# A change to a kernel

A Trainium2 kernel in Tile for eight cores. Each change is traced through the code before it is run; then its result is given, and at the end why.

## The inputs

From the reference program:

~~~python
D_MODEL = 1024
BATCH = 1
SEQ = 256
DEPTH = 2
N_HEADS = 16
HEAD_DIM = D_MODEL // N_HEADS
D_FF = 4 * D_MODEL
N_MIXERS = 2
N_A_LAYERS = (DEPTH + 1) // 2
N_B_LAYERS = DEPTH // 2
NUM_BUCKETS = 32
MAX_DISTANCE = 128
MOBA_BLOCK = 256
MOBA_TOPK = 3
MOBA_Q_CHUNK = 64
DSA_Q_LORA = 256
DSA_KV_LORA = 256
IDX_HEADS = 8
IDX_DIM = 64
DSA_TOPK_MAX = 256
DSA_Q_CHUNK = 128
DSA_IN_DIM = DSA_Q_LORA + DSA_KV_LORA + IDX_DIM + IDX_HEADS
EPS = 1e-6
NEG = -1e30
kernel_name = "hybrid_moba_dsa_decoder"
_drawn_inputs = setup_float32
def setup_float32(seed: int = 0) -> dict:
    key = jax.random.key(0)
    ks = jax.random.split(key, 20)
    D, H, Dh = D_MODEL, N_HEADS, HEAD_DIM
    nrm = lambda k, shape, s: jax.random.normal(k, shape, jnp.float32) * s
    gain = lambda k, shape: 1.0 + 0.05 * jax.random.normal(k, shape, jnp.float32)
    return {
        "x": nrm(ks[0], (BATCH, SEQ, D), 1.0),
        "rel_bias": nrm(ks[1], (NUM_BUCKETS, H), 0.2),
        "ln_attn": gain(ks[2], (DEPTH, D)),
        "ln_mlp": gain(ks[3], (DEPTH, D)),
        "moba_w_qkv": nrm(ks[4], (N_A_LAYERS, D, 3 * D), D ** -0.5),
        "moba_w_o": nrm(ks[5], (N_A_LAYERS, D, D), D ** -0.5),
        "dsa_w_in": nrm(ks[6], (N_B_LAYERS, D, DSA_IN_DIM), D ** -0.5),
        "dsa_g_q": gain(ks[7], (N_B_LAYERS, DSA_Q_LORA)),
        "dsa_g_kv": gain(ks[8], (N_B_LAYERS, DSA_KV_LORA)),
        "dsa_w_uq": nrm(ks[9], (N_B_LAYERS, DSA_Q_LORA, H * Dh), DSA_Q_LORA ** -0.5),
        "dsa_w_qi": nrm(ks[10], (N_B_LAYERS, DSA_Q_LORA, IDX_HEADS * IDX_DIM), DSA_Q_LORA ** -0.5),
        "dsa_w_uk": nrm(ks[11], (N_B_LAYERS, H, Dh, DSA_KV_LORA), DSA_KV_LORA ** -0.5),
        "dsa_w_uv": nrm(ks[12], (N_B_LAYERS, H, DSA_KV_LORA, Dh), DSA_KV_LORA ** -0.5),
        "dsa_w_o": nrm(ks[13], (N_B_LAYERS, H * Dh, D), (H * Dh) ** -0.5),
        "mlp_w_up": nrm(ks[14], (DEPTH, D, D_FF), D ** -0.5),
        "mlp_w_down": nrm(ks[15], (DEPTH, D_FF, D), 0.5 * D_FF ** -0.5),
        "final_norm": gain(ks[16], (D,)),
    }
def setup_float32(seed=0):
    import zlib
    import numpy as np
    out = dict(_drawn_inputs(seed))
    spreads = {}
    factors = {'dsa_g_kv': 3.604}
    for name, (base, spread) in spreads.items():
        noise = np.random.default_rng([zlib.crc32(name.encode()), seed]).standard_normal(out[name].shape)
        drawn = base * np.exp(spread * noise) if base else spread * noise
        out[name] = __import__('jax').numpy.asarray(drawn.astype(out[name].dtype))
    for name, factor in factors.items():
        out[name] = (out[name] * factor).astype(out[name].dtype)
    return out
def setup_inputs():
    return {k: jnp.asarray(v).astype(jnp.bfloat16) for k, v in setup_float32(0).items()}
~~~

## The kernel

This version passes the check below. Parts that the changes do not touch are left out, as marked.

~~~python
import math
import ml_dtypes
import numpy as np
import concourse.bass as bass
from concourse import mybir
BF = mybir.dt.bfloat16
F32 = mybir.dt.float32
A = mybir.AluOpType
AF = mybir.ActivationFunctionType
AX = mybir.AxisListType.X
ALL8 = ("core_a", "core_b", "hbm")
G = [list(range(8))]
NEG = -1e30
EPS = 1e-6
def input_shard_spec():
    return {
        "moba_w_o": (None, None, ALL8),
        "mlp_w_up": (None, None, ALL8),
        "mlp_w_down": (None, ALL8, None),
    }
def _consts():
    eye = np.eye(128, dtype=np.float32)
    j128 = eye[::-1]
    j1 = np.zeros((128, 128), np.float32)
    for half in range(2):
# ... lines 26 to 29 left out
    rep[:32] = np.tile(np.eye(32, dtype=np.float32), (1, 4))
# ... lines 31 to 50 left out
def kernel(tc, ins, outs):
    nc = tc.nc
    E = mybir.EngineType
    with tc.manual_schedule(engines={E.PE, E.Activation, E.DVE}):
        _kernel(tc, nc, ins, outs[0])
def _kernel(tc, nc, ins, out):
# ... lines 57 to 62 left out
    tdram = nc.dram_tensor("bias_scratch", [16, 512], BF)
    tdram2 = nc.dram_tensor("bias_own", [2, 384], BF)
    mm = nc.tensor.matmul
    V, S, PL = nc.vector, nc.scalar, nc.gpsimd
    H2 = range(2)
    with tc.sbuf_pool(name="sb", bufs=1) as pool, tc.sbuf_pool(name="wk", bufs=2) as wk, \
            tc.psum_pool(name="ps", bufs=7) as pp:
        def ps(shape=(128, 512), dt=F32):
            return pp.tile(list(shape), dt, name="ps", tag="ps")
        def T(shape, dt, name, tag=None):
            return pool.tile(list(shape), dt, name=name, tag=tag or name)
        def W(shape, dt, name, bufs=2):
            return wk.tile(list(shape), dt, name=name, tag=name, bufs=bufs)
        def after(load, gate):
            tc.add_manual_dep(
                load.ins, gate.ins.name,
                mybir.DependencyInfo(mybir.DependencyClass.Sync, mybir.DependencyReason.DATA), reason="load order")
        def sync_load(o, i, gate=None):
            d_ = nc.sync.dma_start(out=o, in_=i)
            if gate is not None:
                after(d_, gate)
        zb = T([128, 512], BF, "zb")
        V.memset(zb[:], 0.0)
        pdum = pp.tile([128, 512], F32, name="pdum", tag="pdum", bufs=1)
        def keep_warm(n):
            for _ in range(n):
                mm(pdum[:], zb[:, 0:128], zb[:], start=True, stop=True)
        warm = T([128, 2], F32, "warm")
        V.memset(warm[:], 0.0)
        S.activation(warm[:, 1:2], warm[:, 0:1], AF.Exp)
        xt = [T([128, 1024], BF, f"xt{t}") for t in H2]
        sync_load(xt[0][:], x[0, 0:128, :])
        eyes = T([128, 256], BF, "eyes")
        sync_load(eyes[:], eyes_d[:])
        ident, j128 = eyes[:, 0:128], eyes[:, 128:256]
        rb = T([33, 16], BF, "rb")
        V.memset(rb[32:33], 1.0)
        nc.scalar.dma_start(out=rb[0:32], in_=ins["rel_bias"][:, :])
        oh = T([33, 512], BF, "oh")
        nc.scalar.dma_start(out=oh[:], in_=oh_d[:])
        gl = T([42, 128], BF, "gl")
        nc.scalar.dma_start(out=gl[0:16], in_=ins["ln_attn"][:, :].rearrange("l (k p) -> (l k) p", p=128))
        sync_load(xt[1][:], x[0, 128:256, :])
        pid = nc.sync.partition_id()
        pidv = nc.vector.partition_id()
        wqkv = [T([128, 8, 128], BF, f"wqkv{b}") for b in range(3)]
        def load_qkv(b, gate=None):
            sync_load(wqkv[b][:], ins["moba_w_qkv"][0][:, bass.ds(pid * 128 + b * 1024, 128)]
                      .rearrange("(k p) c -> p k c", p=128), gate)
        onesf = T([128, 128], F32, "onesf")
        V.memset(onesf[:], 1.0)
        mhalf = T([128, 2], F32, "mhalf")
        V.memset(mhalf[:], -0.5)
        epst = T([128, 1], F32, "epst")
        V.memset(epst[:], EPS)
        identf = T([128, 128], F32, "identf")
        V.tensor_copy(identf[:], ident)
        def rsqrt(dst, src):
            n, w = src.shape
            PL.tensor_tensor(dst, src, mhalf[0:n, 0:w], op=A.pow)
        rs = T([128, 2], F32, "rs")
        ss = T([128, 4], F32, "ss")
        pgl, ptb = ps([128, 42], BF), ps([2, 384])
        xp = [[ps([128, 8 // n, 128], BF) for _ in range(n)] for n in (4, 2)]
        gT = T([128, 42], F32, "gT")
        def transpose_x(t):
            for k in range(8):
                nc.tensor.transpose(xp[t][k % len(xp[t])][:, k // len(xp[t])], xt[t][:, k * 128:(k + 1) * 128], ident)
        def square_x(t):
            junk = W([128, 1024], BF, "junk", 1)
            S.activation(junk[:], xt[t][:], AF.Square, accum_out=ss[:, t:t + 1])
        def mean_x(t):
            V.tensor_scalar(ss[:, 2 + t:3 + t], ss[:, t:t + 1], 1.0 / 1024, EPS, op0=A.mult, op1=A.add)
            rsqrt(rs[:, t:t + 1], ss[:, 2 + t:3 + t])
        xT = [[(T([128, 128], BF, f"xh{t}{k}"), T([128, 128], BF, f"xl{t}{k}")) for k in range(8)] for t in H2]
        def split_hi(t, k):
            S.activation(xT[t][k][0][:], xp[t][k % len(xp[t])][:, k // len(xp[t])], AF.Copy, scale=gT[:, k:k + 1])
        def split_lo(t, k):
            V.scalar_tensor_tensor(xT[t][k][1][:], xp[t][k % len(xp[t])][:, k // len(xp[t])], gT[:, k:k + 1], xT[t][k][0][:],
                                   op0=A.mult, op1=A.subtract)
        QT, KT, Vv = [None] * 2, [None] * 2, [None] * 2
        rbc, rd = [None] * 2, [None] * 2
        def row_scale_v(t):
            rd[t] = W([128, 128], F32, "rd")
            V.tensor_scalar(rd[t][:], identf[:], rs[:, t:t + 1], None, op0=A.mult)
        prow = [None] * 2
        def row_scale_mm(t):
            mm(prow[t][:], onesf[:], rd[t][:], start=True, stop=True)
        def row_scale_copy(t):
            rbc[t] = T([128, 128], F32, f"rbc{t}")
            S.copy(rbc[t][:], prow[t][:])
        def project(b, t):
            p = ps([128, 128])
            for k in range(8):
                for e in H2:
                    if b < 2:
                        mm(p[:], wqkv[b][:, k], xT[t][k][e][:], start=k + e == 0, stop=k + e == 8)
                    else:
                        mm(p[:], xT[t][k][e][:], wqkv[2][:, k], start=k + e == 0, stop=k + e == 8)
            return p
        def finish(b, t, p):
            v = T([128, 128], F32, f"qkv{b}{t}")
            if b == 0:
                V.scalar_tensor_tensor(v[:], p[:], 0.125, rbc[t][:], op0=A.mult, op1=A.mult)
                QT[t] = v
            elif b == 1:
                V.tensor_tensor(v[:], p[:], rbc[t][:], op=A.mult)
                KT[t] = v
            else:
                S.activation(v[:], p[:], AF.Copy, scale=rs[:, t:t + 1])
                Vv[t] = v
# ... lines 174 to 190 left out
        def sm_max(t, h, pS):
            nk = 128 * (t + 1)
            V.reduce_max(nms[t][:, h:h + 1], pS[h][:, :nk], axis=AX, negate=True)
        def sm_exp(t, h, pS):
            nk = 128 * (t + 1)
            S.activation(Ps[t][h][:, :nk], pS[h][:, :nk], AF.Exp, bias=nms[t][:, h:h + 1],
                         accum_out=nms[t][:, 2 + h:3 + h])
        def sm_norm(t, h):
            nk = 128 * (t + 1)
            V.reciprocal(nms[t][:, 4 + h:5 + h], nms[t][:, 2 + h:3 + h])
            V.tensor_scalar(Ps[t][h][:, :nk], Ps[t][h][:, :nk], nms[t][:, 4 + h:5 + h], None, op0=A.mult)
        def transpose_p(t):
            for h in H2:
                p = ps([128, 2, 128])
                for kt in range(t + 1):
                    nc.tensor.transpose(p[:, kt], Ps[t][h][:, kt * 128:(kt + 1) * 128], identf[:])
                if h:
                    S.copy(PTs[t][:, h, :t + 1], p[:, :t + 1])
                else:
                    V.tensor_copy(PTs[t][:, h, :t + 1], p[:, :t + 1])
        oTa = []
        def attend(t):
            po = ps([128, 128])
            for h in H2:
                hs = slice(h * 64, h * 64 + 64)
                for kt in range(t + 1):
                    mm(po[hs], Vv[kt][:, hs], PTs[t][:, h, kt], start=kt == 0, stop=kt == t)
            oT = T([128, 2, 128], BF, f"oT{t}")
            S.copy(oT[:, 0], po[:])
            V.tensor_tensor(oT[:, 1], po[:], oT[:, 0], op=A.subtract)
            oa = T([128, 8, 2, 128], BF, f"oTa{t}")
            with tc.collective(replica_groups=G, shared_outs=[oa[:]], sems=1, stream=f"half{t}") as cc:
                inc = cc.remote_dma_broadcast_einops(oa[:], oT[:], remote_sem=cc.sems[0],
                                                     repeat="R p e f -> S p R e f")
                cc.wait_inc(cc.sems[0], inc, acquire=[oa[:]])
            oTa.append(oa)
        keep_warm(3)
        square_x(0)
        transpose_x(0)
        load_qkv(0)
        load_qkv(1)
        rb2 = T([33, 2], BF, "rb2")
        V.tensor_copy(rb2[:], rb[:, bass.ds(pidv * 2, 2)])
        mm(ptb[:], rb2[:], oh[:, 0:384], start=True, stop=True)
        nc.tensor.transpose(pgl[:, 0:16], gl[0:16], ident[0:16, 0:16])
        mean_x(0)
        V.tensor_copy(gT[:, 0:16], pgl[:, 0:16])
        tb2 = T([2, 384], BF, "tb2")
        tcopy = V.tensor_copy(tb2[:], ptb[:])
        nc.sync.dma_start(out=tdram2[:, :], in_=tb2[:])
        transpose_x(1)
        load_qkv(2, tcopy)
        for h in H2:
            s_ = tdram2[h:h + 1, 0:256].copy()
            s_ = bass.AP(tensor=s_.tensor, offset=s_.offset, ap=[[1, 128], [1, 256]])
            nc.sync.dma_start(out=strip[:, h], in_=s_)
        xo = T([128, 2, 128], BF, "xo")
        sync_load(xo[:], x[0][:, bass.ds(pid * 128, 128)].rearrange("(t p) c -> p t c", p=128), tcopy)
        wo1 = T([128, 8, 128], BF, "wo1")
        sync_load(wo1[:], ins["moba_w_o"][0].rearrange("(k p) c -> p k c", p=128), tcopy)
        sync_load(gl[16:32], ins["ln_mlp"][:, :].rearrange("l (k p) -> (l k) p", p=128), tcopy)
        sync_load(gl[32:40], ins["final_norm"][:].rearrange("(k p) -> k p", p=128), tcopy)
        sync_load(gl[40:42], ins["dsa_g_q"][0].rearrange("(k p) -> k p", p=128), tcopy)
        wup = [T([128, 8, 512], BF, f"wup{l}") for l in H2]
        wdn = [T([128, 4, 1024], BF, f"wdn{l}") for l in H2]
        def load_up(l, gate):
            for k in range(4):
                sync_load(wup[l][:, 2 * k:2 * k + 2], ins["mlp_w_up"][l][256 * k:256 * (k + 1), :]
                          .rearrange("(k p) c -> p k c", p=128), gate)
        def load_down(l, gate, js=range(4)):
            for j in js:
                sync_load(wdn[l][:, j], ins["mlp_w_down"][l][128 * j:128 * (j + 1), :], gate)
# ... lines 263 to 265 left out
            split_lo(0, k)
            if k == 1:
                row_scale_v(0)
                row_scale_mm(0)
            if k == 5:
                row_scale_copy(0)
        keep_warm(2)
        p = project(0, 0)
        square_x(1)
        finish(0, 0, p)
        split_hi(1, 0)
        split_hi(1, 1)
        split_lo(1, 0)
# ... lines 279 to 288 left out
        pS, _ = scores(0)
# ... lines 290 to 322 left out
            sm_max(1, h, pS)
            sm_exp(1, h, pS)
        load_up(0, tcopy)
        load_down(0, tcopy, (0, 1))
        load_down(0, s1_mm, (2, 3))
        sm_norm(1, 0)
        sm_norm(1, 1)
        def split_x(src, gcol, i, t):
            xs = T([128, 2, 128], BF, f"xs{i}{t}")
            S.activation(xs[:, 0], src, AF.Copy, scale=gcol)
            V.scalar_tensor_tensor(xs[:, 1], src, gcol, xs[:, 0], op0=A.mult, op1=A.subtract)
            return xs
        def gather_x(xs, i, t):
            xa = T([128, 8, 2, 128], BF, f"xa{i}{t}")
            with tc.collective(replica_groups=G, shared_outs=[xa[:]], sems=1, stream=f"half{t}") as cc:
                inc = cc.remote_dma_broadcast_einops(xa[:], xs[:], remote_sem=cc.sems[0], repeat="R p e f -> S p R e f")
                cc.wait_inc(cc.sems[0], inc, acquire=[xa[:]])
            return xa
        def sum_x(xT_, i, t):
            sq = W([128, 128], F32, "sq")
            S.activation(sq[:], xT_, AF.Square)
            p = ps([1, 128])
            mm(p[:], onesf[:, 0:1], sq[:], start=True, stop=True)
            s1 = T([1, 128], F32, f"s1{i}{t}")
            S.copy(s1[:], p[:])
            s8 = T([8, 128], F32, f"s8{i}{t}")
            so = [s8[:]]
            xw = None
            if i:
                xw = T([128, 8, 16], F32, f"xw{t}")
                so.append(xw[:])
            with tc.collective(replica_groups=G, shared_outs=so, sems=len(so), stream=f"sums{t}") as cc:
                inc2 = cc.remote_dma_broadcast_einops(s8[:], s1[:], remote_sem=cc.sems[0], repeat="R p f -> S (R p) f")
                if i:
                    inc3 = cc.remote_dma_broadcast_einops(
                        xw[:], xT_.rearrange("p (s t) -> p s t", s=8), remote_sem=cc.sems[1],
                        rearrange="R p S t -> S p R t")
                cc.wait_inc(cc.sems[0], inc2, acquire=[s8[:]])
                if i:
                    cc.wait_inc(cc.sems[1], inc3, acquire=[xw[:]])
            return s8, xw
        x1a, s81 = [None] * 2, [None] * 2
        pa = [T([128, 9, 128], F32, f"pa{t}") for t in H2]
        def out_proj(t):
            p = ps([128, 128])
            mm(p[:], xo[:, t], ident, start=True, stop=False)
            for k in range(8):
                for e in H2:
                    mm(p[:], wo1[:, k], oTa[t][:, k, e], start=False, stop=k + e == 8)
            xs = split_x(p[:], gown[:, 0:1], 0, t)
            V.tensor_copy(pa[t][:, 8], p[:])
            x1a[t] = gather_x(xs, 0, t)
        out_proj(0)
        transpose_p(1)
        attend(1)
        s81[0], _ = sum_x(pa[0][:, 8], 0, 0)
        keep_warm(3)
        hT = []
        r2bc = []
        def up0(t, j2):
            p = ps([128, 2, 128])
            for j in H2:
                for k in range(8):
                    for e in H2:
                        c0 = (2 * j2 + j) * 128
                        last = mm(p[:, j], wup[0][:, k, c0:c0 + 128], x1a[t][:, k, e],
                                  start=k + e == 0, stop=k + e == 8)
            js = slice(2 * j2, 2 * j2 + 2)
            hh = hT[t]
            r = W([128, 2, 128], F32, "r")
            S.activation(r[:], p[:], AF.Relu)
            S.activation(hh[:, js, 0], r[:], AF.Square)
            r2 = W([128, 2, 128], F32, "r2")
            V.tensor_tensor(r2[:], r[:], r[:], op=A.mult)
            V.tensor_tensor(hh[:, js, 1], r2[:], hh[:, js, 0], op=A.subtract)
            return last
        def norm2(t):
            p = ps([128, 128])
            mm(p[:], onesf[0:8, :], s81[t][:], start=True, stop=True)
            v = T([128, 128], F32, f"r2bc{t}")
            V.tensor_scalar(v[:], p[:], 1.0 / 1024, EPS, op0=A.mult, op1=A.add)
            V.reciprocal(v[:], v[:])
            r2bc.append(v)
        for t in H2:
            hT.append(T([128, 4, 2, 128], BF, f"hT{t}"))
        gate1a = up0(0, 0)
        out_proj(1)
        x3p = T([128, 2, 2, 8, 64], BF, "x3p", tag="oTa0")
        V.memset(x3p[:].rearrange("p e t m n -> p (e t m n)"), 0.0)
        gate1 = up0(0, 1)
        s81[1], _ = sum_x(pa[1][:, 8], 0, 1)
        win = T([128, 8, 584], BF, "win")
        for k in range(4):
            sync_load(win[:, 2 * k:2 * k + 2], ins["dsa_w_in"][0][256 * k:256 * (k + 1), :]
                      .rearrange("(k p) c -> p k c", p=128), gate1)
        cp = T([128, 576], BF, "cp")
        j1, rep, blk = cp[:, 0:128], cp[0:32, 128:256], cp[0:64, 256:320]
# ... lines 420 to 426 left out
        gk = T([128, 2], BF, "gk")
        sync_load(gk[:], ins["dsa_g_kv"][0].rearrange("(p b) -> p b", b=2), gate1)
        wuq = T([128, 2, 1024], BF, "wuq")
        for c in H2:
            sync_load(wuq[:, c], ins["dsa_w_uq"][0][128 * c:128 * (c + 1), :], gate1)
        wuk = T([128, 8, 256], BF, "wuk")
        for c in H2:
            sync_load(wuk[:, 4 * c:4 * c + 4], ins["dsa_w_uk"][0][8 * c:8 * c + 8]
                      .rearrange("(j a) d c -> (a d) j c", a=2), gate1)
        norm2(0)
        up0(1, 0)
        p = ps([16, 512])
        mm(p[:], rb[:], oh[:], start=True, stop=True)
        tb = T([16, 512], BF, "tb")
        V.tensor_copy(tb[:], p[:])
        nc.sync.dma_start(out=tdram[:, :], in_=tb[:])
        b1 = T([128, 4, 256], BF, "b1")
        for half in H2:
            for g in range(4):
                s_ = tdram[4 * g:4 * g + 1, bass.ds(240 - 128 * half - pid * 16, 256)].copy()
                s_ = bass.AP(tensor=s_.tensor, offset=s_.offset, ap=[[512, 4], [1, 16], [1, 256]])
                nc.sync.dma_start(out=b1[half * 64:(half + 1) * 64, g], in_=s_)
        up0(1, 1)
        norm2(1)
        def down0(t, n):
            p = ps([128, 2, 128])
            for m2 in H2:
                m = 2 * n + m2
                for j in range(4):
                    for e in H2:
                        last = mm(p[:, m2], wdn[0][:, j, m * 128:(m + 1) * 128], hT[t][:, j, e],
                                  start=j + e == 0, stop=j + e == 4)
            V.tensor_tensor(prs[t][:, 2 * n:2 * n + 2], p[:],
                            r2bc[t][:].unsqueeze(1).broadcast_to((128, 2, 128)), op=A.mult)
            return last
        def exchange0(t):
            q = pa[t]
            with tc.collective(replica_groups=G, shared_outs=[q[:, 0:8]], sems=1, stream=f"half{t}") as cc:
                inc = cc.remote_dma_broadcast_einops(q[:, 0:8], prs[t][:], remote_sem=cc.sems[0],
                                                     rearrange="R p S f -> S p R f")
                cc.wait_inc(cc.sems[0], inc, acquire=[q[:, 0:8]])
        prs = [T([128, 8, 128], F32, f"pr{t}") for t in H2]
        for n in range(4):
            down0(0, n)
        exchange0(0)
        x2T = [T([128, 128], F32, f"x2T{t}") for t in H2]
        def reduce2(t, a_, b_):
            V.tensor_reduce(x2T[t][:, a_:b_], pa[t][:, :, a_:b_].rearrange("p r f -> p f r"), axis=AX, op=A.add)
        down0(1, 0)
# ... lines 476 to 486 left out
        gk8 = T([128, 2], F32, "gk8")
# ... lines 488 to 490 left out
        for a_ in H2:
# ... lines 492 to 496 left out
        kiT, kd, pss, ckv = [None] * 2, [None] * 2, [None] * 2, [None] * 2
        ckvT = T([128, 2, 256], BF, "ckvT")
        def key_index(t):
            p = ps([128, 128])
            key_index_mm(t, p, range(8))
            key_index_fin(t, p)
        def key_index_mm(t, p, ks):
            for k in ks:
                for e in H2:
                    g_ = mm(p[:], wki[:, k].rearrange("p a d -> p (a d)"), x2a[t][:, k, e],
                            start=k + e == 0, stop=k + e == 8)
            return g_
        def key_index_fin(t, p):
            v = T([128, 128], F32, f"kiT{t}")
            S.copy(v[:], p[:])
            kiT[t] = v
        def key_norm(t):
            p = ps([128, 1])
            mm(p[:], s82[t][:], onesf[0:8, 0:1], start=True, stop=True)
            r = T([128, 4], F32, f"rk{t}")
            V.tensor_scalar(r[:, 0:1], p[:], 1.0 / 1024, EPS, op0=A.mult, op1=A.add)
            rsqrt(r[:, 1:2], r[:, 0:1])
            pss[t] = r
        def key_diag(t):
            d = T([128, 128], F32, f"kd{t}")
            V.tensor_scalar(d[:], identf[:], pss[t][:, 1:2], None, op0=A.mult)
            kd[t] = d
        def inv_norm(dst, ssq, mx, tmp):
            PL.tensor_scalar(tmp[0], ssq, 1.0 / 256, None, op0=A.mult)
            PL.tensor_scalar(tmp[1], mx, EPS, None, op0=A.mult)
            PL.tensor_tensor(tmp[0], tmp[0], tmp[1], op=A.add)
            rsqrt(dst, tmp[0])
        def latent_mm(t):
            p = ps([128, 256])
            for k in range(8):
                mm(p[:], x2a[t][:, k, 0], win[:, k, 256:512], start=k == 0, stop=k == 7)
            return p
        def latent_sq(t, p):
            sq = W([128, 256], F32, "sqk", 1)
            a = T([128, 4], F32, f"sk{t}")
            S.activation(sq[:], p[:], AF.Square, accum_out=a[:, 0:1])
            inv_norm(a[:, 3:4], a[:, 0:1], pss[t][:, 0:1], (a[:, 1:2], a[:, 2:3]))
            return a
        def latent_fin(t, p, a):
            v = T([128, 256], BF, f"ckv{t}")
            S.activation(v[:], p[:], AF.Copy, scale=a[:, 3:4])
            ckv[t] = v
        def latent_t(t):
            p = ps([128, 2, 128], BF)
            for c in H2:
                nc.tensor.transpose(p[:, c], ckv[t][:, c::2], ident)
            S.copy(ckvT[:, :, t * 128:(t + 1) * 128], p[:])
        x2o = T([128, 8, 2, 32], BF, "x2o")
        s8o = T([8, 32], F32, "s8o")
        def own(t):
            V.tensor_copy(x2o[:, :, :, t * 16:(t + 1) * 16], x2a[t][:, :, :, bass.ds(pidv * 16, 16)])
        for h in H2:
            reduce2(1, 64 * h, 64 * h + 64)
        x2a[1] = gather_x(split_x(x2T[1][:], gown[:, 1:2], 1, 1), 1, 1)
        own(0)
        key_index(0)
        pk0 = latent_mm(0)
        s82[1], xw[1] = sum_x(x2T[1][:], 1, 1)
        key_norm(0)
        a0 = latent_sq(0, pk0)
        V.tensor_copy(s8o[:, 0:16], s82[0][:, bass.ds(pidv * 16, 16)])
        keep_warm(8)
        own(1)
        key_diag(0)
        pq = []
        for c in H2:
            p = ps([128, 32])
            for k in range(8):
                for e in H2:
                    mm(p[:], win[:, k, c * 128:(c + 1) * 128], x2o[:, k, e], start=k + e == 0, stop=k + e == 8)
            pq.append(p)
        cqT = T([128, 2, 2, 32], BF, "cqT")
        for c in H2:
# ... lines 575 to 619 left out
        for t in H2:
# ... lines 621 to 625 left out
            s_ = T([128, 32], F32, f"scT{t}")
            V.tensor_reduce(s_[:], rl[:].rearrange("p a (j q) -> p q (a j)", q=32), axis=AX, op=A.add)
            s4 = T([128, 4, 32], F32, f"scR{t}")
            V.tensor_copy(s4[:], s_[:].unsqueeze(1).broadcast_to((128, 4, 32)))
            scT.append(s4)
        key_diag(1)
        pct = ps([32, 256])
        for k in range(4):
            mm(pct[:], x2o[:, k, 0], win[:, k, 0:256], start=k == 0, stop=False, skip_group_check=True)
        for t in H2:
            mm(psc[:, t * 128:(t + 1) * 128], scT[t][:].rearrange("p r q -> p (r q)"), kd[t][:],
               start=False, stop=t == 1, skip_group_check=True)
        for k in range(4, 8):
            mm(pct[:], x2o[:, k, 0], win[:, k, 0:256], start=False, stop=k == 7, skip_group_check=True)
        pmx = ps([32, 1])
        mm(pmx[:], s8o[:], onesf[0:8, 0:1], start=True, stop=True)
        sw = [T([128, 256], F32, "sw0"), T([128, 256], F32, "sw1")]
        m8 = T([128, 8, 8], F32, "m8")
        cur = psc
        for i in range(8):
            V.max(m8[:, i], cur[:])
            V.match_replace(sw[i % 2][:], m8[:, i], cur[:], -3e38)
            cur = sw[i % 2]
        unsel = T([128, 256], BF, "unsel")
        V.tensor_scalar(unsel[:], cur[:], -2e38, -NEG, op0=A.is_gt, op1=A.mult)
        sqc = T([32, 256], F32, "sqc")
        a = T([32, 8], F32, "sq_")
        S.activation(sqc[:], pct[:], AF.Square, accum_out=a[:, 0:1])
        S.activation(a[:, 1:2], pmx[:], AF.Copy, scale=1.0 / 1024, bias=EPS)
        inv_norm(a[:, 4:5], a[:, 0:1], a[:, 1:2], (a[:, 2:3], a[:, 3:4]))
        latent_fin(0, pk0, a0)
        x2w = T([128, 8, 32], F32, "x2w")
        for t in H2:
            S.copy(x2w[:, :, t * 16:(t + 1) * 16], xw[t][:])
        pk1 = latent_mm(1)
        cqn = T([32, 256], BF, "cqn")
        S.activation(cqn[:], pct[:], AF.Copy, scale=a[:, 4:5])
        a1 = latent_sq(1, pk1)
        latent_t(0)
# ... lines 665 to 677 left out
        latent_fin(1, pk1, a1)
        keep_warm(2)
        qlT = T([128, 2, 8, 2, 32], BF, "qlT", tag="wqkv1")
        for a_ in H2:
            p = ps([128, 2, 8, 32])
            for c in H2:
                for j in range(8):
                    mm(p[:, c, j], wuk[a_ * 64:(a_ + 1) * 64, j, c::2],
                       qnT[a_ * 64:(a_ + 1) * 64, j], start=True, stop=True)
            for c in H2:
                S.activation(qlT[:, c, :, a_], p[:, c], AF.Copy, scale=gk8[:, c:c + 1])
        keep_warm(4)
        latent_t(1)
        qlTf = qlT[:].rearrange("p c j a q -> p c (j a q)")
        p3 = []
        for mh in H2:
            p = ps([128, 4, 32])
            mm(p[:].rearrange("p m t -> p (m t)"), identf[:], x2w[:, 4 * mh:4 * mh + 4].rearrange("p m t -> p (m t)"),
               start=True, stop=False, skip_group_check=True)
            p3.append(p)
        pl, Pg = [], []
# ... lines 699 to 706 left out
        for g in range(4):
            L = W([128, 256], F32, "L", 4)
            V.tensor_tensor_reduce(out=L[:], in0=pl[g][:], in1=unsel[:], scale=1.0, scalar=3e38,
                                   op0=A.add, op1=A.min, accum_out=nm[:, g:g + 1])
            P = W([128, 256], BF, "Pb", 4)
# ... lines 712 to 715 left out
        o2T = T([128, 8, 32], BF, "o2T")
        def norm_p(g):
            V.reciprocal(nm[:, 8 + g:9 + g], nm[:, 4 + g:5 + g])
            V.tensor_scalar(Pg[g][:], Pg[g][:], nm[:, 8 + g:9 + g], None, op0=A.mult)
        def trans_p(g):
            pt = ps([128, 2, 128], BF)
            for t in H2:
                nc.tensor.transpose(pt[:, t], Pg[g][:, t * 128:(t + 1) * 128], ident)
            if g % 2:
                V.tensor_copy(P2T[:, :, g], pt[:])
            else:
                S.copy(P2T[:, :, g], pt[:])
        def mix(gp):
            fs = slice(gp * 256, gp * 256 + 256)
            for c in H2:
                p = ps([128, 256])
                for t in H2:
                    mm(p[:], ckv[t][:, c::2], P2T[:, t].rearrange("p g r -> p (g r)")[:, fs],
                       start=t == 0, stop=t == 1)
                if c:
                    S.activation(olT[:, c, fs], p[:], AF.Copy, scale=gkf[:, c:c + 1])
                else:
                    V.tensor_scalar(olT[:, c, fs], p[:], gkf[:, c:c + 1], None, op0=A.mult)
        def heads(gp):
            p = ps([128, 4, 32])
            for h in range(8 * gp, 8 * gp + 8):
                a_, j = h % 2, h // 2
                for c in H2:
                    mm(p[a_ * 64:(a_ + 1) * 64, j - 4 * gp], wuv[:, h, c], olT[:, c, h * 32:(h + 1) * 32],
                       start=c == 0, stop=c == 1)
            V.tensor_copy(o2T[:, 4 * gp:4 * gp + 4], p[:])
        def project2(kh, mh):
            for m in range(4):
                for k in range(4 * kh, 4 * kh + 4):
                    mm(p3[mh][:, m], wo2[:, k, (4 * mh + m) * 128:(4 * mh + m + 1) * 128], o2T[:, k],
                       start=False, stop=kh == 1 and k == 7, skip_group_check=True)
        norm_p(0)
        trans_p(0)
        norm_p(1)
        trans_p(1)
        norm_p(2)
        mix(0)
        norm_p(3)
        trans_p(2)
        trans_p(3)
        heads(0)
        mix(1)
        project2(0, 0)
        project2(0, 1)
        heads(1)
        project2(1, 0)
        x3a = []
        x3q = x3p[:].rearrange("p e t m (i c) -> p e t m i c", c=4)
        sq = T([128, 8, 32], F32, "tsq")
        def send_x3(mh):
            x3s = T([128, 4, 32], BF, f"x3s{mh}")
            V.tensor_tensor(x3s[:], p3[mh][:],
                            gT[:, 24 + 4 * mh:28 + 4 * mh].unsqueeze(2).broadcast_to((128, 4, 32)), op=A.mult)
            xa = T([128, 8, 4, 32], BF, f"x3a{mh}", tag=f"xa0{mh}")
            with tc.collective(replica_groups=G, shared_outs=[xa[:]], sems=1, stream=f"half{mh}") as cc:
                inc = cc.remote_dma_broadcast_einops(xa[:], x3s[:], remote_sem=cc.sems[0],
                                                     repeat="R p e f -> S p R e f")
                cc.wait_inc(cc.sems[0], inc, acquire=[xa[:]])
            x3a.append(xa)
        def spread_x3(mh):
            S.activation(sq[:, 4 * mh:4 * mh + 4], p3[mh][:], AF.Square)
            for c in (2 * mh, 2 * mh + 1):
                m0 = 2 * (c % 2)
                src = p3[mh][:, m0:m0 + 2].rearrange("p m (t i) -> p t m i", t=2)
                S.copy(x3q[:, 0, :, 2 * c:2 * c + 2, :, c], src)
                V.tensor_tensor(x3q[:, 1, :, 2 * c:2 * c + 2, :, c], src, x3q[:, 0, :, 2 * c:2 * c + 2, :, c],
                                op=A.subtract)
        p4 = [ps([64, 256]) for _ in H2]
        def residual(t):
            for m in range(8):
                for e in H2:
                    mm(p4[t][:, (m % 2) * 128:(m % 2 + 1) * 128], x3p[:, e, t, m], ident,
                       start=m + e == 0, stop=False, skip_group_check=True)
        send_x3(0)
        project2(1, 1)
        send_x3(1)
        for mh in H2:
# ... lines 798 to 800 left out
        r3g = T([128, 2], F32, "r3g")
        def norm3():
            sr = T([128, 32], F32, "tsr")
            V.tensor_reduce(sr[:], sq[:].rearrange("p m t -> p t m"), axis=AX, op=A.add)
            p = ps([16, 2])
            for t in H2:
                mm(p[:, t:t + 1], sr[:, t * 16:(t + 1) * 16], onesf[:, 0:1], start=True, stop=True)
            r3 = T([16, 2], F32, "r3")
            V.tensor_scalar(r3[:], p[:], 1.0 / 1024, EPS, op0=A.mult, op1=A.add)
            V.reciprocal(r3[:], r3[:])
            with tc.collective(replica_groups=G, shared_outs=[r3g[:]], sems=1, stream="norm") as cc:
                inc = cc.remote_dma_broadcast_einops(r3g[:], r3[:], remote_sem=cc.sems[0], repeat="R p f -> S (R p) f")
                cc.wait_inc(cc.sems[0], inc, acquire=[r3g[:]])
        h1 = T([128, 4, 256], BF, "h1", tag="hT0")
        pj = [ps([128, 256]) for _ in range(4)]
        for mh in H2:
            if mh:
                norm3()
            for j in range(4):
                for k in range(4):
                    mm(pj[j][:], wup[1][:, 4 * mh + k, j * 128:(j + 1) * 128],
                       x3a[mh][:, :, k].rearrange("p r (t i) -> p t r i", t=2),
                       start=mh + k == 0, stop=mh + k == 4)
        for j in range(4):
            r = W([128, 256], F32, "r")
            S.activation(r[:], pj[j][:], AF.Relu)
            V.tensor_tensor(h1[:, j], r[:], r[:], op=A.mult)
        residual(0)
        blkf = T([64, 64], F32, "blkf")
        V.tensor_copy(blkf[:], blk)
        pa1 = []
        for t in H2:
            pr1 = T([128, 1024], BF, f"pr1{t}", tag=f"pr{t}")
            for nh in H2:
                pq_ = [ps([128, 256]), ps([128, 256])]
                for n2 in H2:
                    for j in range(4):
                        c0 = nh * 512 + n2 * 256
                        mm(pq_[n2][:], h1[:, j, t * 128:(t + 1) * 128], wdn[1][:, j, c0:c0 + 256],
                           start=j == 0, stop=j == 3)
                S.activation(pr1[:, nh * 512:nh * 512 + 256], pq_[0][:], AF.Copy, scale=r3g[:, t:t + 1])
                V.tensor_scalar(pr1[:, nh * 512 + 256:nh * 512 + 512], pq_[1][:], r3g[:, t:t + 1], None, op0=A.mult)
            q = T([128, 1024], BF, f"pa1{t}", tag=f"xt{t}")
            with tc.collective(replica_groups=G, shared_outs=[q[:]], sems=1, stream=f"half{t}") as cc:
                inc = cc.remote_dma_broadcast_einops(q[:], pr1[:], remote_sem=cc.sems[0],
                                                     rearrange="R (S q) f -> S (R q) f")
                cc.wait_inc(cc.sems[0], inc, acquire=[q[:]])
            pa1.append(q)
        residual(1)
        for t in H2:
            for c in range(4):
                mm(p4[t][:], sel[:, c], pa1[t][:, c * 256:(c + 1) * 256], start=False, stop=c == 3,
                   skip_group_check=True)
            sq4 = T([64, 256], F32, f"sq4{t}")
            r4 = T([64, 4], F32, f"r4{t}")
            S.activation(sq4[:], p4[t][:], AF.Square, accum_out=r4[:, 0:1])
            p = ps([64, 1])
            mm(p[:], blkf[:], r4[:, 0:1], start=True, stop=True)
# ... lines 859 to 863 left out
            with tc.collective(replica_groups=G, shared_outs=[ya[:]], sems=1, stream=f"half{t}") as cc:
                inc = cc.remote_dma_broadcast_einops(ya[:], yt[:], remote_sem=cc.sems[0], repeat="R p f -> S p R f")
                cc.wait_inc(cc.sems[0], inc, acquire=[ya[:]])
            eng = nc.scalar if t else nc.sync
            eng.dma_start(out=out[0][t * 128:(t + 1) * 128, :]
                          .rearrange("(r i) (c f) -> (i c) r f", r=8, c=4), in_=ya[:])
~~~

## The check

Each version is built for the chip and then run in the instruction-level simulator with its race detector on. The run must end, and the outputs must be finite and agree with the reference within bounds. A version can fail by a data race, a semaphore race, a deadlock, NaN or inf, wrong values, a read of memory that it has not written, or a refusal by the build. The simulator fills memory that was never written with NaN and refuses most reads of bytes that still belong to an earlier tile. Tile gives a tile its slot at its first write; tiles of one tag take their slots in the order in which the code first writes them, while other ready work may be reordered; a deadlock over slots is found when the kernel is built.

## Change 1, to the kernel above

~~~diff
--- before.py
+++ after.py
@@ -98,10 +98,10 @@
         rb = T([33, 16], BF, "rb")
         V.memset(rb[32:33], 1.0)
         nc.scalar.dma_start(out=rb[0:32], in_=ins["rel_bias"][:, :])
+        gl = T([42, 128], BF, "gl")
+        nc.scalar.dma_start(out=gl[0:16], in_=ins["ln_attn"][:, :].rearrange("l (k p) -> (l k) p", p=128))
         oh = T([33, 512], BF, "oh")
         nc.scalar.dma_start(out=oh[:], in_=oh_d[:])
-        gl = T([42, 128], BF, "gl")
-        nc.scalar.dma_start(out=gl[0:16], in_=ins["ln_attn"][:, :].rearrange("l (k p) -> (l k) p", p=128))
         sync_load(xt[1][:], x[0, 128:256, :])
         pid = nc.sync.partition_id()
         pidv = nc.vector.partition_id()
@@ -130,10 +130,9 @@
                 nc.tensor.transpose(xp[t][k % len(xp[t])][:, k // len(xp[t])], xt[t][:, k * 128:(k + 1) * 128], ident)
         def square_x(t):
             junk = W([128, 1024], BF, "junk", 1)
-            S.activation(junk[:], xt[t][:], AF.Square, accum_out=ss[:, t:t + 1])
+            S.activation(junk[:], xt[t][:], AF.Square, scale=1.0 / 32, accum_out=ss[:, t:t + 1])
         def mean_x(t):
-            V.tensor_scalar(ss[:, 2 + t:3 + t], ss[:, t:t + 1], 1.0 / 1024, EPS, op0=A.mult, op1=A.add)
-            rsqrt(rs[:, t:t + 1], ss[:, 2 + t:3 + t])
+            PL.tensor_scalar(rs[:, t:t + 1], ss[:, t:t + 1], EPS, -0.5, op0=A.add, op1=A.pow)
         xT = [[(T([128, 128], BF, f"xh{t}{k}"), T([128, 128], BF, f"xl{t}{k}")) for k in range(8)] for t in H2]
         def split_hi(t, k):
             S.activation(xT[t][k][0][:], xp[t][k % len(xp[t])][:, k // len(xp[t])], AF.Copy, scale=gT[:, k:k + 1])
@@ -224,21 +223,22 @@
                                                      repeat="R p e f -> S p R e f")
                 cc.wait_inc(cc.sems[0], inc, acquire=[oa[:]])
             oTa.append(oa)
-        keep_warm(3)
+        keep_warm(5)
         square_x(0)
         transpose_x(0)
         load_qkv(0)
         load_qkv(1)
         rb2 = T([33, 2], BF, "rb2")
         V.tensor_copy(rb2[:], rb[:, bass.ds(pidv * 2, 2)])
+        nc.tensor.transpose(pgl[:, 0:16], gl[0:16], ident[0:16, 0:16])
         mm(ptb[:], rb2[:], oh[:, 0:384], start=True, stop=True)
-        nc.tensor.transpose(pgl[:, 0:16], gl[0:16], ident[0:16, 0:16])
+        V.tensor_copy(gT[:, 0:16], pgl[:, 0:16])
         mean_x(0)
-        V.tensor_copy(gT[:, 0:16], pgl[:, 0:16])
         tb2 = T([2, 384], BF, "tb2")
         tcopy = V.tensor_copy(tb2[:], ptb[:])
         nc.sync.dma_start(out=tdram2[:, :], in_=tb2[:])
         transpose_x(1)
+        keep_warm(2)
         load_qkv(2, tcopy)
         for h in H2:
             s_ = tdram2[h:h + 1, 0:256].copy()
@@ -269,7 +269,6 @@
                 row_scale_mm(0)
             if k == 5:
                 row_scale_copy(0)
-        keep_warm(2)
         p = project(0, 0)
         square_x(1)
         finish(0, 0, p)
@@ -326,7 +325,6 @@
         load_down(0, tcopy, (0, 1))
         load_down(0, s1_mm, (2, 3))
         sm_norm(1, 0)
-        sm_norm(1, 1)
         def split_x(src, gcol, i, t):
             xs = T([128, 2, 128], BF, f"xs{i}{t}")
             S.activation(xs[:, 0], src, AF.Copy, scale=gcol)
@@ -370,13 +368,15 @@
                 for e in H2:
                     mm(p[:], wo1[:, k], oTa[t][:, k, e], start=False, stop=k + e == 8)
             xs = split_x(p[:], gown[:, 0:1], 0, t)
+            if t == 0:
+                sm_norm(1, 1)
             V.tensor_copy(pa[t][:, 8], p[:])
             x1a[t] = gather_x(xs, 0, t)
         out_proj(0)
         transpose_p(1)
         attend(1)
+        keep_warm(3)
         s81[0], _ = sum_x(pa[0][:, 8], 0, 0)
-        keep_warm(3)
         hT = []
         r2bc = []
         def up0(t, j2):
@@ -410,7 +410,6 @@
         x3p = T([128, 2, 2, 8, 64], BF, "x3p", tag="oTa0")
         V.memset(x3p[:].rearrange("p e t m n -> p (e t m n)"), 0.0)
         gate1 = up0(0, 1)
-        s81[1], _ = sum_x(pa[1][:, 8], 0, 1)
         win = T([128, 8, 584], BF, "win")
         for k in range(4):
             sync_load(win[:, 2 * k:2 * k + 2], ins["dsa_w_in"][0][256 * k:256 * (k + 1), :]
@@ -434,7 +433,6 @@
             sync_load(wuk[:, 4 * c:4 * c + 4], ins["dsa_w_uk"][0][8 * c:8 * c + 8]
                       .rearrange("(j a) d c -> (a d) j c", a=2), gate1)
         norm2(0)
-        up0(1, 0)
         p = ps([16, 512])
         mm(p[:], rb[:], oh[:], start=True, stop=True)
         tb = T([16, 512], BF, "tb")
@@ -446,6 +444,8 @@
                 s_ = tdram[4 * g:4 * g + 1, bass.ds(240 - 128 * half - pid * 16, 256)].copy()
                 s_ = bass.AP(tensor=s_.tensor, offset=s_.offset, ap=[[512, 4], [1, 16], [1, 256]])
                 nc.sync.dma_start(out=b1[half * 64:(half + 1) * 64, g], in_=s_)
+        up0(1, 0)
+        s81[1], _ = sum_x(pa[1][:, 8], 0, 1)
         up0(1, 1)
         norm2(1)
         def down0(t, n):
@@ -516,16 +516,14 @@
             r = T([128, 4], F32, f"rk{t}")
             V.tensor_scalar(r[:, 0:1], p[:], 1.0 / 1024, EPS, op0=A.mult, op1=A.add)
             rsqrt(r[:, 1:2], r[:, 0:1])
+            PL.tensor_scalar(r[:, 2:3], r[:, 0:1], EPS, None, op0=A.mult)
             pss[t] = r
         def key_diag(t):
             d = T([128, 128], F32, f"kd{t}")
-            V.tensor_scalar(d[:], identf[:], pss[t][:, 1:2], None, op0=A.mult)
+            S.activation(d[:], identf[:], AF.Copy, scale=pss[t][:, 1:2])
             kd[t] = d
-        def inv_norm(dst, ssq, mx, tmp):
-            PL.tensor_scalar(tmp[0], ssq, 1.0 / 256, None, op0=A.mult)
-            PL.tensor_scalar(tmp[1], mx, EPS, None, op0=A.mult)
-            PL.tensor_tensor(tmp[0], tmp[0], tmp[1], op=A.add)
-            rsqrt(dst, tmp[0])
+        def inv_norm(dst, msq, emx):
+            PL.tensor_scalar(dst, msq, emx, -0.5, op0=A.add, op1=A.pow)
         def latent_mm(t):
             p = ps([128, 256])
             for k in range(8):
@@ -534,8 +532,8 @@
         def latent_sq(t, p):
             sq = W([128, 256], F32, "sqk", 1)
             a = T([128, 4], F32, f"sk{t}")
-            S.activation(sq[:], p[:], AF.Square, accum_out=a[:, 0:1])
-            inv_norm(a[:, 3:4], a[:, 0:1], pss[t][:, 0:1], (a[:, 1:2], a[:, 2:3]))
+            S.activation(sq[:], p[:], AF.Square, scale=1.0 / 16, accum_out=a[:, 0:1])
+            inv_norm(a[:, 3:4], a[:, 0:1], pss[t][:, 2:3])
             return a
         def latent_fin(t, p, a):
             v = T([128, 256], BF, f"ckv{t}")
@@ -545,7 +543,8 @@
             p = ps([128, 2, 128], BF)
             for c in H2:
                 nc.tensor.transpose(p[:, c], ckv[t][:, c::2], ident)
-            S.copy(ckvT[:, :, t * 128:(t + 1) * 128], p[:])
+            for c in H2:
+                S.activation(ckvT[:, c, t * 128:(t + 1) * 128], p[:, c], AF.Copy, scale=gk8[:, c:c + 1])
         x2o = T([128, 8, 2, 32], BF, "x2o")
         s8o = T([8, 32], F32, "s8o")
         def own(t):
@@ -560,7 +559,7 @@
         key_norm(0)
         a0 = latent_sq(0, pk0)
         V.tensor_copy(s8o[:, 0:16], s82[0][:, bass.ds(pidv * 16, 16)])
-        keep_warm(8)
+        keep_warm(2)
         own(1)
         key_diag(0)
         pq = []
@@ -629,6 +628,8 @@
             V.tensor_copy(s4[:], s_[:].unsqueeze(1).broadcast_to((128, 4, 32)))
             scT.append(s4)
         key_diag(1)
+        pmx = ps([32, 1])
+        mm(pmx[:], s8o[:], onesf[0:8, 0:1], start=True, stop=True)
         pct = ps([32, 256])
         for k in range(4):
             mm(pct[:], x2o[:, k, 0], win[:, k, 0:256], start=k == 0, stop=False, skip_group_check=True)
@@ -637,8 +638,6 @@
                start=False, stop=t == 1, skip_group_check=True)
         for k in range(4, 8):
             mm(pct[:], x2o[:, k, 0], win[:, k, 0:256], start=False, stop=k == 7, skip_group_check=True)
-        pmx = ps([32, 1])
-        mm(pmx[:], s8o[:], onesf[0:8, 0:1], start=True, stop=True)
         sw = [T([128, 256], F32, "sw0"), T([128, 256], F32, "sw1")]
         m8 = T([128, 8, 8], F32, "m8")
         cur = psc
@@ -650,9 +649,9 @@
         V.tensor_scalar(unsel[:], cur[:], -2e38, -NEG, op0=A.is_gt, op1=A.mult)
         sqc = T([32, 256], F32, "sqc")
         a = T([32, 8], F32, "sq_")
-        S.activation(sqc[:], pct[:], AF.Square, accum_out=a[:, 0:1])
-        S.activation(a[:, 1:2], pmx[:], AF.Copy, scale=1.0 / 1024, bias=EPS)
-        inv_norm(a[:, 4:5], a[:, 0:1], a[:, 1:2], (a[:, 2:3], a[:, 3:4]))
+        S.activation(a[:, 1:2], pmx[:], AF.Copy, scale=EPS / 1024, bias=EPS * EPS)
+        S.activation(sqc[:], pct[:], AF.Square, scale=1.0 / 16, accum_out=a[:, 0:1])
+        inv_norm(a[:, 4:5], a[:, 0:1], a[:, 1:2])
         latent_fin(0, pk0, a0)
         x2w = T([128, 8, 32], F32, "x2w")
         for t in H2:
@@ -684,8 +683,7 @@
                 for j in range(8):
                     mm(p[:, c, j], wuk[a_ * 64:(a_ + 1) * 64, j, c::2],
                        qnT[a_ * 64:(a_ + 1) * 64, j], start=True, stop=True)
-            for c in H2:
-                S.activation(qlT[:, c, :, a_], p[:, c], AF.Copy, scale=gk8[:, c:c + 1])
+            S.copy(qlT[:, :, :, a_], p[:])
         keep_warm(4)
         latent_t(1)
         qlTf = qlT[:].rearrange("p c j a q -> p c (j a q)")
@@ -721,7 +719,7 @@
             pt = ps([128, 2, 128], BF)
             for t in H2:
                 nc.tensor.transpose(pt[:, t], Pg[g][:, t * 128:(t + 1) * 128], ident)
-            if g % 2:
+            if g == 3:
                 V.tensor_copy(P2T[:, :, g], pt[:])
             else:
                 S.copy(P2T[:, :, g], pt[:])
@@ -749,20 +747,15 @@
                 for k in range(4 * kh, 4 * kh + 4):
                     mm(p3[mh][:, m], wo2[:, k, (4 * mh + m) * 128:(4 * mh + m + 1) * 128], o2T[:, k],
                        start=False, stop=kh == 1 and k == 7, skip_group_check=True)
-        norm_p(0)
-        trans_p(0)
-        norm_p(1)
-        trans_p(1)
-        norm_p(2)
+        for g in range(4):
+            norm_p(g)
+            trans_p(g)
         mix(0)
-        norm_p(3)
-        trans_p(2)
-        trans_p(3)
+        mix(1)
         heads(0)
-        mix(1)
+        heads(1)
         project2(0, 0)
         project2(0, 1)
-        heads(1)
         project2(1, 0)
         x3a = []
         x3q = x3p[:].rearrange("p e t m (i c) -> p e t m i c", c=4)
@@ -811,41 +804,48 @@
             with tc.collective(replica_groups=G, shared_outs=[r3g[:]], sems=1, stream="norm") as cc:
                 inc = cc.remote_dma_broadcast_einops(r3g[:], r3[:], remote_sem=cc.sems[0], repeat="R p f -> S (R p) f")
                 cc.wait_inc(cc.sems[0], inc, acquire=[r3g[:]])
-        h1 = T([128, 4, 256], BF, "h1", tag="hT0")
-        pj = [ps([128, 256]) for _ in range(4)]
-        for mh in H2:
-            if mh:
-                norm3()
-            for j in range(4):
-                for k in range(4):
-                    mm(pj[j][:], wup[1][:, 4 * mh + k, j * 128:(j + 1) * 128],
-                       x3a[mh][:, :, k].rearrange("p r (t i) -> p t r i", t=2),
-                       start=mh + k == 0, stop=mh + k == 4)
-        for j in range(4):
-            r = W([128, 256], F32, "r")
-            S.activation(r[:], pj[j][:], AF.Relu)
-            V.tensor_tensor(h1[:, j], r[:], r[:], op=A.mult)
-        residual(0)
+        h1 = T([128, 4, 2, 128], BF, "h1", tag="hT0")
+        for t in H2:
+            pj = [ps([128, 2, 128]) for _ in H2]
+            for mh in H2:
+                if t and mh == 0:
+                    norm3()
+                for j in range(4):
+                    for k in range(4):
+                        mm(pj[j // 2][:, j % 2].rearrange("p (r i) -> p r i", r=8),
+                           wup[1][:, 4 * mh + k, j * 128:(j + 1) * 128],
+                           x3a[mh][:, :, k, t * 16:(t + 1) * 16],
+                           start=mh + k + j % 2 == 0, stop=mh + k == 4, skip_group_check=True)
+            for j2 in H2:
+                r = W([128, 2, 128], F32, "r")
+                S.activation(r[:], pj[j2][:], AF.Relu)
+                V.tensor_tensor(h1[:, 2 * j2:2 * j2 + 2, t], r[:], r[:], op=A.mult)
         blkf = T([64, 64], F32, "blkf")
         V.tensor_copy(blkf[:], blk)
-        pa1 = []
+        pa1 = [T([128, 1024], BF, f"pa1{t}", tag=f"xt{t}") for t in H2]
+        def exchange1(t, nh, fs):
+            q = pa1[t]
+            with tc.collective(replica_groups=G, shared_outs=[q[:, fs]], sems=1, stream=f"half{(t + nh) % 2}") as cc:
+                inc = cc.remote_dma_broadcast_einops(q[:, fs], pr1s[t][:, fs], remote_sem=cc.sems[0],
+                                                     rearrange="R (S q) f -> S (R q) f")
+                cc.wait_inc(cc.sems[0], inc, acquire=[q[:, fs]])
+        pr1s = []
         for t in H2:
             pr1 = T([128, 1024], BF, f"pr1{t}", tag=f"pr{t}")
+            pr1s.append(pr1)
             for nh in H2:
                 pq_ = [ps([128, 256]), ps([128, 256])]
                 for n2 in H2:
                     for j in range(4):
                         c0 = nh * 512 + n2 * 256
-                        mm(pq_[n2][:], h1[:, j, t * 128:(t + 1) * 128], wdn[1][:, j, c0:c0 + 256],
+                        mm(pq_[n2][:], h1[:, j, t], wdn[1][:, j, c0:c0 + 256],
                            start=j == 0, stop=j == 3)
                 S.activation(pr1[:, nh * 512:nh * 512 + 256], pq_[0][:], AF.Copy, scale=r3g[:, t:t + 1])
                 V.tensor_scalar(pr1[:, nh * 512 + 256:nh * 512 + 512], pq_[1][:], r3g[:, t:t + 1], None, op0=A.mult)
-            q = T([128, 1024], BF, f"pa1{t}", tag=f"xt{t}")
-            with tc.collective(replica_groups=G, shared_outs=[q[:]], sems=1, stream=f"half{t}") as cc:
-                inc = cc.remote_dma_broadcast_einops(q[:], pr1[:], remote_sem=cc.sems[0],
-                                                     rearrange="R (S q) f -> S (R q) f")
-                cc.wait_inc(cc.sems[0], inc, acquire=[q[:]])
-            pa1.append(q)
+                if t:
+                    exchange1(t, nh, slice(nh * 512, nh * 512 + 512))
+            if not t:
+                exchange1(t, 0, slice(0, 1024))
         residual(1)
         for t in H2:
             for c in range(4):
~~~

### Trace

1. Hunks in diff order.
 - Prologue: the `gl` load is issued before `oh` on the scalar queue.
 - `square_x`/`mean_x`: Square gets `scale=1.0 / 32`; the rsqrt becomes one Pool op on `ss`, `rs`.
 - Warm-ups: `keep_warm` counts and places change (`pdum` only). The `pgl` transpose comes before the `ptb` matmul, and the `gT` copy before `mean_x`.
 - `sm_norm(1, 1)` moves into `out_proj(0)`; a `keep_warm(3)` moves ahead of `sum_x`.
 - `sum_x(pa[1][:, 8], 0, 1)` and `up0(1, 0)` move later.
 - `key_norm` writes `r[:, 2:3]`; `key_diag` goes to ScalarE; `inv_norm` becomes one Pool op; `latent_sq` and `a` follow.
 - `latent_t` applies `gk8`; `qlT` becomes a plain copy.
 - `pmx` is written before `pct`.
 - `trans_p` engine choice changes; the `norm_p`/`trans_p`/`mix`/`heads` order changes.
 - Layer-1 MLP: `h1` becomes [128,4,2,128], with two `pj` banks per t and `norm3()` at t=1. `residual(0)` is deleted. `exchange1` splits the t=1 send into two column halves.

2. Is the norm arithmetic preserved? Squaring `x/32` and summing gives sum/1024, and `(v + EPS)^-0.5` matches. Squaring with 1/16 gives sum/256. `r[:, 2:3]` is EPS times `r[:, 0:1]`, as the old `tmp[1]` was. For the queries, `scale=EPS / 1024, bias=EPS * EPS` equals EPS·(sum/1024+EPS). The Pool operands `ss`, `rs`, `a` and `r` are all SBUF; the PSUM source `pmx` is read by ScalarE. `r` is [128,4], so column 2 exists, and `key_norm` writes it before `latent_sq` reads it. Values agree.

3. Prologue PSUM. First writes are four `xp[0]` tiles, then `pgl`, `ptb`, then two `xp[1]`: eight tiles for seven slots. The eighth needs a release. `tcopy = V.tensor_copy(tb2[:], ptb[:])` frees `ptb`, and it depends only on the `ptb` matmul, which precedes `transpose_x(1)` on PE. DVE ahead of it does the `gT` copy, which needs `pgl`, also earlier on PE. No cycle appears. `gl[0:16]` is written by the scalar-queue load before the transpose reads it.

4. Moves in attention and layer-0 MLP. `sm_norm(1, 1)` runs inside `out_proj(0)`, and `transpose_p(1)`, which reads `Ps[1][1]`, follows it. `sum_x(..., 0, 1)` reads `pa[1][:, 8]`, copied in `out_proj(1)` earlier, and `norm2(1)`, which reads `s81[1]`, comes after `up0(1, 1)`. `gate1` is still `up0(0, 1)`. These hold.

5. Does moving `gk8` change the scores? `ckvT[:, c]` has partition p holding feature 2p+c, from `ckv[t][:, c::2]`. `qlT[:, c]` uses `wuk[..., c::2]`, so the same (p, c) contracts. Scaling either factor by `gk8[:, c:c + 1]` gives the same product apart from bf16 rounding. `gk8` is allocated before, though its writer is in left-out lines. `S.copy(qlT[:, :, :, a_], p[:])` has [128,2,8,32] on both sides.

6. `pmx` before `pct`: both end up live together in either version, and ScalarE reads `pmx` then `pct`. `s8o` columns 0:16 are written in shown code; the second half's copy is left out but unmoved. In the tail, `mix(0)` needs `P2T` for g=0,1 and `mix(1)` for g=2,3, both after all four `trans_p`. `heads(1)` follows `mix(1)`, and `project2(1, 0)` follows `heads(1)`. Each order is respected.

7. New `pj` groups. For j=0, mh=0, k=0, `start` is true (sum 0) and clears the whole 2 KiB bank. For j=1, mh=0, k=0 the sum is 1, so no start. The Trainium skill's PSUM page says a matmul without first_mm overwrites where the bit is clear, so columns 128:256 begin correctly. Middle: j=1, mh=0, k=2 accumulates. Last: mh=1, k=3 stops (sum 4). For j=2, `pj[1]` starts again in its own bank. The shapes are r=8 by i=16 on both sides. `h1[:, j, t]` keeps (r i) order, as the old slice at t*128 did.

8. `norm3()` runs at t=1, mh=0, before any `r3g` read by `pr1`. `exchange1` for t=0 sends columns 0:1024 on half0; for t=1, nh=0 it sends 0:512 on half1, and nh=1 sends 512:1024 on half0. Together `pa1[1]` is fully covered before `pa1[t][:, c * 256:...]` is read, each part acquired by `wait_inc`. Each call makes its own collective and semaphore. Closed by `acquire=[q[:, fs]]`.

9. Who opens `p4[0]`? In the kernel before, `residual(0)` wrote `p4[0]` with `start=m + e == 0`: m=0, e=0 started the bank and the remaining fifteen matmuls followed without a start over columns 0:256. The diff deletes that call. No added line in any hunk calls `residual(0)`; the only printed call left is `residual(1)`, which writes `p4[1]`. Lines 798 to 800 are left out and unchanged; a duplicate call there is not assumed.
 So the first write of `p4[0]` is `mm(p4[t][:], sel[:, c], pa1[t]..., start=False, stop=c == 3, skip_group_check=True)` at t=0, c=0. The skipped group check means the group test is switched off for it.

10. What lies in that slot? `p4[0]` takes its slot at that first write. The "ps" tiles first written just before it are eight `pq_` tiles ([128,256] fp32, each with a start matmul over columns 0:256), then `p4[1]`. With seven slots, cycling would give `p4[0]` the bank of the third `pq_`. Even with other slot choices, the recent users `pq_` and `pj` cover columns 0:256 on all four quadrants.
 The PSUM page states that a matmul sets bits on its columns and that nothing but a first_mm clears them. At c=0 the bits over partitions 0:64, columns 0:256 are therefore set, and the matmul adds to the old down-projection values: it reads bytes of an earlier tile. If the bits were clear instead, it would overwrite, and the output half for t=0 would lack the residual `x3`, giving finite wrong values.

11. Weighing. Steps 2 to 8 close. The deleted `residual(0)` is certain on every schedule. The first symptom is expected at the c=0 matmul into `p4[0]`, which accumulates onto a stale bank without an opening write; a simulator that follows written-bits and tile ownership should refuse it. Wrong values rank second, should that accumulate be let through. The forecast is a read of another tile's data.

Verdict before the run: it reads memory that it has not written, or goes out of bounds (chance of passing: 4 in 100).

### Result

The version was refused by the build.

~~~text
AssertionError: tensor_scalar on nc.gpsimd: op0=add and op1=pow must each be one of bypass, add, subtract, mult, max, min, is_equal, is_gt, is_ge, is_le, is_lt, the Pool engine's TENSOR_SCALAR op set (neuron-cc: NCC_IXCG966 "Instruction engine check failed (Pool)"; a bit-vector op pair is a Vector-engine-only form there, NCC_IBIR766). not_equal and the bit-vector ops run on nc.vector.tensor_scalar; divide, pow, mod and abs_max on neither engine's tensor_scalar
~~~

## Trying a fix

The build refuses a `tensor_scalar` on `nc.gpsimd` with `op0=add` and `op1=pow`, because `pow` is outside Pool's TENSOR_SCALAR op set. Change 1 put this pair in two printed places, `mean_x` and `inv_norm`. The kernel before used `pow` only through `rsqrt`, a Pool `tensor_tensor` against `mhalf`, and that version passed. A repair can form `ss + EPS` and `msq + emx` with an allowed add, then call `rsqrt`; the folded scales stay. `nc.vector.tensor_scalar` is no alternative, since the message denies it `pow` too. Behind the refusal stands the deletion found in step 9: no printed line opens `p4[0]`, whose first printed matmul has `start=False`. Restoring `residual(0)` after the `h1` loop supplies the opening write and the residual.

~~~diff
--- before.py
+++ after.py
@@ -133,5 +133,6 @@
             S.activation(junk[:], xt[t][:], AF.Square, scale=1.0 / 32, accum_out=ss[:, t:t + 1])
         def mean_x(t):
-            PL.tensor_scalar(rs[:, t:t + 1], ss[:, t:t + 1], EPS, -0.5, op0=A.add, op1=A.pow)
+            PL.tensor_scalar(rs[:, t:t + 1], ss[:, t:t + 1], EPS, None, op0=A.add)
+            rsqrt(rs[:, t:t + 1], rs[:, t:t + 1])
         xT = [[(T([128, 128], BF, f"xh{t}{k}"), T([128, 128], BF, f"xl{t}{k}")) for k in range(8)] for t in H2]
         def split_hi(t, k):
@@ -524,5 +525,6 @@
             kd[t] = d
         def inv_norm(dst, msq, emx):
-            PL.tensor_scalar(dst, msq, emx, -0.5, op0=A.add, op1=A.pow)
+            PL.tensor_tensor(dst, msq, emx, op=A.add)
+            rsqrt(dst, dst)
         def latent_mm(t):
             p = ps([128, 256])
@@ -821,4 +823,5 @@
                 S.activation(r[:], pj[j2][:], AF.Relu)
                 V.tensor_tensor(h1[:, 2 * j2:2 * j2 + 2, t], r[:], r[:], op=A.mult)
+        residual(0)
         blkf = T([64, 64], F32, "blkf")
         V.tensor_copy(blkf[:], blk)
~~~

Both Pool sums use `add`, and `pow` returns to the form that already built. The in-place operands are one column of the same partitions, in SBUF. `residual(0)` opens `p4[0]` before the down projection; `p4[0]`, `p4[1]` and successive `pq_` pairs fit in seven slots. The remaining risks are the split `exchange1` sends into one tile and the shared `pj` banks, neither of which has run yet. A pass is likely. Chance of passing: 80 in 100.

The patched version passed the check.

The run confirms that the build takes both replaced Pool forms and that the outputs agree in the simulator; the patched version was not run on a chip. The patch cures the refusal, giving up the single-op fold and the deletion of `residual(0)`. No run tested `residual(0)` alone, so its need rests on the code. "The kernel before used `pow` only through `rsqrt`" holds for printed lines; left-out ones are not shown.

## Why change 1 failed

Both ops of a Pool `tensor_scalar` must belong to that instruction's set; the rule comes from the message. The merged op's arithmetic was right, and only its instruction form is refused. Before the change `rsqrt` protected these lines: its exponent sits in the tile `mhalf`, in a different instruction. The message does not say which call it met; likely `mean_x`, called in the prologue.

On a chip. The build refuses this version, so no program exists and nothing reaches a chip.

The trace in hindsight. Step 2 went wrong. It checked the values of the merged op and called its operands legal because `ss`, `rs`, `a` and `r` lie in SBUF; it never asked whether Pool's `tensor_scalar` takes `A.pow`. The printed `rsqrt` was the cue: it spends a constant tile `mhalf` on a `tensor_tensor` power, while every printed Pool `tensor_scalar` in the earlier kernel is a mult. That hints at the restriction; the set itself stands only in the message.

Step 9 found a second fault by reading: with `residual(0)` deleted, no printed matmul opens `p4[0]` with `start=True`. The patched version restores the call, and no run reached the simulator without it, so the symptom forecast in step 11 stays untested. Ranking that symptom first was wrong, since a refused instruction precedes any simulation. With it, step 11's "Steps 2 to 8 close" falls too. Step 10's third `pq_` bank holds only if the slots cycle, as the step says. Its remark that nothing but a first_mm clears the bits is too wide: by the PSUM page of the Trainium skill, a PE transpose of 1- or 2-byte elements clears the bank's bits too.

To carry over. When a change puts a power, or any other new op, into a Pool `tensor_scalar`, check each of `op0` and `op1` against that instruction's op set, separately from the arithmetic and the operands' memory; a power accepted in `tensor_tensor` does not show it is accepted there.
